# A change to a kernel

A Trainium2 kernel in raw Bass. Each change is traced through the code before it is run; then its result is given, and at the end why.

## The inputs

From the reference program:

~~~python
D_MODEL = 1024
BATCH = 1
SEQ = 256
DEPTH = 2
F32 = jnp.float32
PLE_DIM = 256
EPS = 1e-6
NEG = -1e30
TINY = 1e-30
SSD_W = D_MODEL
SSD_HEAD_DIM = 64
SSD_H = SSD_W // SSD_HEAD_DIM
SSD_G = 2
SSD_HG = SSD_H // SSD_G
SSD_N = 128
SSD_CONV = 5
SSD_XBC = SSD_W + 2 * SSD_G * SSD_N
SSD_CHUNK = 64
HG_W = D_MODEL
HG_HEAD_DIM = 128
HG_H = HG_W // HG_HEAD_DIM
HG_CHUNK = 16
ML_W = D_MODEL
ML_HEAD_DIM = 128
ML_H = ML_W // ML_HEAD_DIM
ML_CHUNK = 64
N_BRANCH = 3
D_FF = 2816
FFN_CONV = 3
IN_SIZES = (SSD_W, SSD_XBC, 2 * SSD_H,
            HG_W, 2 * HG_W, HG_W, HG_W,
            ML_W, ML_W, ML_W, 2 * ML_H, 2 * ML_H, ML_W,
            N_BRANCH * D_MODEL)
N_IN = sum(IN_SIZES)
DEPTH_2 = 1
MIX_WIDTH = D_MODEL
ATTN_WIDTH = MIX_WIDTH // 2
POOL_WIDTH = MIX_WIDTH - ATTN_WIDTH
N_DIFF_HEADS = 4
DIFF_HEAD_DIM = ATTN_WIDTH // (2 * N_DIFF_HEADS)
DIFF_VALUE_DIM = 2 * DIFF_HEAD_DIM
ROT_DIM = DIFF_HEAD_DIM // 4
ROPE_THETA = 500000.0
Q_BLOCK = 128
TOP_K_IN_GROUP = 2
def setup_inputs(seed=0):
    out = dict(first_inputs(seed))
    for name, value in second_inputs(seed + 1).items():
        if name != "x":
            out[name + "_2"] = value
    return out
def setup_inputs(seed=0):
    import zlib
    import numpy as np
    out = dict(_drawn_inputs(seed))
    spreads = {}
    factors = {'ssd_d': 6.849,
     'ssd_norm_g': 3.826,
     'hg_lb_raw': 5.278,
     'hg_norm_g': 6.539,
     'ml_i_bias': 8.0,
     'ml_norm_g': 7.413,
     'norm_ffn_g': 2.998,
     'ffn_conv_b': 3.005,
     'norm1_g_2': 8.0,
     'lambda_q1_2': 8.0,
     'lambda_k1_2': 8.0,
     'lambda_q2_2': 3.501,
     'lambda_k2_2': 8.0,
     'subln_g_2': 8.0,
     'pool_scale_2': 4.29,
     'norm2_g_2': 6.824,
     'b_router_group_2': 8.0,
     'b_router_expert_2': 8.0,
     'final_g_2': 2.957}
    for name, (base, spread) in spreads.items():
        noise = np.random.default_rng([zlib.crc32(name.encode()), seed]).standard_normal(out[name].shape)
        drawn = base * np.exp(spread * noise) if base else spread * noise
        out[name] = jnp.asarray(drawn.astype(out[name].dtype))
    for name, factor in factors.items():
        out[name] = (out[name] * factor).astype(out[name].dtype)
    return out
~~~

## The kernel

This version passes the check below. Parts that the changes do not touch are left out, as marked.

~~~python
from contextlib import ExitStack
import numpy as np
import concourse.bass as bass
from concourse import mybir
F32 = mybir.dt.float32
U32 = mybir.dt.uint32
F32R = mybir.dt.float32r
I32 = mybir.dt.int32
ONE_BITS = 0x3F800000
ALU = mybir.AluOpType
ACT = mybir.ActivationFunctionType
AX_X = mybir.AxisListType.X
P = 128
D = 1024
S = 256
KC = D // P
T = S // P
DEPTH = 2
# ... lines 19 to 33 left out
GBANKS = 3
# ... lines 35 to 42 left out
UNITS = len(KINDS)
# ... lines 44 to 78 left out
USE, USES = bank_uses()
# ... lines 80 to 104 left out
GROUPS, PER_GROUP = 4, 8
EXPERTS = GROUPS * PER_GROUP
# ... lines 107 to 113 left out
ROUTER = WOUT2 + 4
MOE = ROUTER + 1
# ... lines 116 to 124 left out
SLOTS = 32
# ... lines 126 to 182 left out
    def __init__(self, sem, per_layer, credit=0):
        self.sem, self.per, self.credit = sem, per_layer, credit
    def at(self, lay, n):
        return lay * self.per + (self.credit + n)
class Steps:
    def __init__(self, eng, sem):
        self.eng, self.sem, self.n = eng, sem, 0
    def done(self, ins):
        ins.then_inc(self.sem, 1)
        self.n += 1
    def wait(self, back=0):
        self.eng.wait_ge(self.sem, self.n - back)
def program(nc, stream, par_d, con_d, x_d, par2_d, con2_d, out, upto=None):
    ctx = ExitStack()
    with ctx:
        def sb(name, shape, dt=F32):
            return ctx.enter_context(nc.sbuf_tensor(name, shape, dt))
        def sem(name):
            return ctx.enter_context(nc.semaphore(name))
        with nc.sbuf_tensor("ring", [P, RING, UNIT], F32) as ring, nc.sbuf_tensor("arena", [P, 130, S], F32) as arena:
            pass
        ring_r = sb("ring_r", [P, RING, UNIT], F32R)
        as_r, at = {}, 0
# ... lines 206 to 211 left out
        with nc.sbuf_tensor("u", [P, KC, S], F32) as u:
# ... lines 213 to 215 left out
        with nc.sbuf_tensor("place_of_parameters", [P, UNIT], F32) as par_place:
# ... lines 217 to 219 left out
        with nc.sbuf_tensor("place_of_rows", [P, UNIT], F32) as rows_place:
# ... lines 221 to 231 left out
        rstd = sb("rstd", [P, 2, 2, S])
        small = sb("small", [P, 256])
        rowt = sb("rowt", [EXPERTS, S])
        mod = sb("mod", [P, 80])
        eps = sb("eps", [P, 1])
        path = sb("path", [P, 1])
        def chunks(at, n):
            return arena[:, at:at + n, :]
# ... lines 240 to 244 left out
        def flat(at, n):
            return arena[:, at:at + n, :].rearrange("p c s -> p (c s)")
# ... lines 247 to 255 left out
        HID, FT, PLE, PLG = 8, (98, 100), 42, 50
# ... lines 257 to 263 left out
        PADA, PADB, EA, WA, WAT, RD = 28, 33, (38, 42), (46, 48), (50, 52), 54
        HIDE, UAGAIN, ROW = (0, 4), 8, 128
# ... lines 266 to 276 stand in the diff
        ident = con[:, CON["ident"]:CON["ident"] + P]
        ones = con[:, CON["ones"]:CON["ones"] + P]
        mtmp = arena[0:8, XTOK:XTOK + 6, :].rearrange("p (i d) s -> p i d s", d=2)
        rtmp = arena[0:96, XTOK + 6:XTOK + 8, :]
# ... lines 281 to 292 left out
        def high_at(n):
# ... lines 294 to 298 left out
                return WSCAN[i]
            i -= len(SCAN)
# ... lines 301 to 306 stand in the diff
            return chunks_r(at, 16).rearrange("p (d h) s -> p d (h s)", d=2)[:, :, 0:4 * S]
        def scan_u(k, n):
# ... lines 309 to 323 left out
        def p2(name, i=0, n=1):
            at = PAR2[name]
            return flat(PAR2_AT, 3)[:, at + i:at + i + n]
# ... lines 327 to 329 left out
        par_in, con_in, stored = sem("par_landed"), sem("ones_landed"), sem("stored")
# ... lines 331 to 334 left out
        unit_done = signal("unit_done", UNITS)
        freed = [signal(f"bank{i}_read", USES_PER_BANK) for i in range(GBANKS)]
        center = signal("center_taps_done", 6 + 22)
        sq_ready = signal("squares_ready", 8)
        ss_ready = signal("square_sums_ready", 2)
        rs_ready = signal("rstd_ready", 2)
        u_ready = signal("u_ready", 16)
        ur_ready = signal("u_scaled_by_rstd", 4)
# ... lines 343 to 420 left out
        h_new = signal("h_sums_ready", 4)
# ... lines 422 to 425 left out
        rope_mm, rope_ok = sem("rope_turned"), sem("rope_done")
        v2T, v2T_cp = sem("v2_transposed"), sem("v2_copied")
        sc_ok, sc_max, sc_exp, w2_ok = sem("scores_ready"), sem("score_maxima"), sem("score_exps"), sem("diff_weights_ready")
        w2T, w2T_cp, o2_ok = sem("diff_weights_transposed"), sem("diff_weights_copied"), sem("diff_sums")
        o2_sq, o2_ss, o2_rs, o2_fin = sem("diff_squares"), sem("diff_square_sums"), sem("diff_rstd"), sem("diff_out")
        pool_d, pool_mm, pool_fin = sem("pool_means"), sem("pool_products"), sem("pool_out")
        r_sh, r_exp, r_w, r_T, r_wT = (sem(f"route_{n}") for n in
                                             ("shifted", "exps", "weights", "transposed", "rows"))
        wb_mm, wb_free = sem("expert_row_spread"), sem("expert_up_read")
        e4_freed = sem("expert_bank3_read")
        gate_ok, hide_ok, y2_fin = sem("expert_gate"), sem("expert_hidden"), sem("x_final")
        utT, utT_cp = sem("u_transposed"), sem("u_by_token_copied")
# ... lines 438 to 442 left out
        ye_cp, wn_cp, s_sum = sem("slot_outputs_copied"), sem("slot_weights_copied"), sem("slots_summed")
        B2 = DEPTH * UNITS
        def done2(m):
            return unit_done.sem, B2 + m + 1
# ... lines 447 to 611 left out
        for at, n in enumerate(tail):
# ... lines 613 to 626 left out
        n_layers = DEPTH if second else 1
# ... lines 628 to 630 left out
        in_order = [m for k, n in sched for m in
                    ([n] if k in ("unit", "products") else [ADA1 + 2 * n, ADA1 + 2 * n + 1] if k == "ada" else [])]
# ... lines 633 to 643 stand in the diff
        @block.sync
        def _(sp):
            total = n_units if upto and not second else B2 + MOE
            sp.dma_start(con[:, 0:2 * P], con_d[:, 0:2 * P]).then_inc(con_in, 16)
            for n in range(RING):
                if n == 0:
                    sp.wait_ge(x_in[1], 16)
                part = KC * 96 if n == 0 else UNIT
                sp.dma_start(ring[:, n, 0:part], stream[n][:, 0:part]).then_inc(landed[n], 16)
            sp.dma_start(con[:, 2 * P:NKEPT], con_d[:, 2 * P:NKEPT]).then_inc(con_rest, 16)
            sp.dma_start(con_layers[:], con_d[:, NKEPT:NCON]).then_inc(con_rest, 16)
            looped = min(total, B2) // RING
            with sp.Fori(1, looped) as i:
                for r in range(RING):
                    sp.wait_ge(unit_done.sem, i * RING + (r - RING + 1))
                    sp.dma_start(ring[:, r, :], stream[i * RING + r]).then_inc(landed[r], 16)
# ... lines 660 to 678 left out
            if second:
# ... lines 680 to 688 left out
                sp.wait_ge(*done2(ROUTER))
                expert_unit(18)
                sp.wait_ge(utT, 4)
                expert_unit(19)
                for n in range(PLACES, 2 * PLACES):
                    sp.wait_ge(*done2(MOE + n - PLACES))
                    sp.dma_start(e_slot(n), stream[B2 + MOE + n]).then_inc(e_sem(n), 16)
                again = PLACES + E_ONCE
                rounds, rest = divmod(EXPERTS * 6 - 2 * PLACES, ERING)
                with sp.Fori(1, rounds + 1) as i:
                    for r in range(ERING):
                        sp.wait_ge(unit_done.sem, i * ERING + (B2 + MOE + again + r - ERING + 1))
                        sp.dma_start(e_slot(again + r), stream[i * ERING + (B2 + MOE + again + r)]).then_inc(e_landed[r], 16)
                for r in range(rest):
                    n = again + (rounds + 1) * ERING + r
# ... lines 704 to 712 stand in the diff
            pool.dma_start(mod[:, 64:72], par2_d[:, PAR2["c"]:PAR2["c"] + 8]).then_inc(par2_in, 16)
            for lay in range(n_layers):
# ... lines 715 to 724 left out
                for k in range(SSD_H):
                    if k >= 4:
                        pool.wait_ge(arg_ok.sem, arg_ok.at(lay, k - 3))
                    pool.dma_start(flat(SPREAD[k % 4], 2), rows_d[k:k + 1].broadcast_to([P, 2 * S])).then_inc(bc_in[k % 4], 16)
# ... lines 729 to 740 left out
        def _(pe):
# ... lines 742 to 747 left out
            def unit(lay, n):
# ... lines 749 to 771 left out
                bank = G[use % GBANKS]
# ... lines 773 to 1076 left out
            def norm2(n, pieces=range(4)):
                for j in pieces:
                    norm_sum(DEPTH, 4 * (n - 1), j)
# ... lines 1080 to 1244 left out
            for i in range(T):
                o = A[0][:, i * 64:i * 64 + 36]
                for k in range(KC):
                    if i == 0:
                        pe.wait_ge(u_ready.sem, u_ready.at(DEPTH, 2 * KC + k + 1))
                    for g in QUARTERS:
                        pe.matmul(o[g:g + 32], u[:, k, i * P + g:i * P + g + 32], w[:, k, 0:36], start=(k == 0), stop=False,
                                  skip_group_check=True)
                mm = pe.matmul(o, con[0:1, CON["ones"]:CON["ones"] + P], p2("b_route", 0, 36)[0:1], start=False, stop=True,
                               skip_group_check=True)
            mm.then_inc(unit_done.sem, 1)
            for q in range(4):
# ... lines 1257 to 1262 stand in the diff
                for j in range(T):
                    for g in QUARTERS:
                        pe.matmul(A[0][g:g + 32, 256 + 32 * i:288 + 32 * i], cn("fw", j * S + i * P + g, j * S + i * P + g + 32),
                                  member[:, j], start=(j == 0), stop=(j == T - 1), skip_group_check=True)
            for j in range(T):
                for g in QUARTERS:
# ... lines 1269 to 1287 stand in the diff
                    mm = pe.transpose(A[1][0:32, i * P:(i + 1) * P], small[:, 128 + 32 * i:160 + 32 * i], ident)
                mm.then_inc(r_T, 1)
# ... lines 1290 to 1295 left out
                with pe.Fori(0, (EXPERTS - 6) // 2) as i:
                    for a in range(2):
# ... lines 1298 to 1303 stand in the diff
                    pe.wait_ge(x_cp, q)
                for c in range(KC):
                    for i in range(T):
                        for g in QUARTERS:
                            mm = pe.matmul(G[1][g:g + 32, c * 2 * SLOTS:(c + 1) * 2 * SLOTS],
                                           utok[:, i, c * P + g:c * P + g + 32], pick2[:, i, :],
                                           start=(i == 0), stop=(i == T - 1), skip_group_check=True)
                mm.then_inc(x_mm, 1)
            def slot_gate_up(i, c):
# ... lines 1313 to 1318 left out
                for j in range(4):
# ... lines 1320 to 1322 left out
                    for k in range(2):
                        for g in QUARTERS:
                            mm = pe.matmul(G[0][g:g + 32, 0:S], xe[:, 2 * j + k, a * SLOTS:(a + 1) * SLOTS],
                                           w[:, k, g * 8:g * 8 + S], start=(j == k == 0), stop=(j == 3 and k == 1),
                                           skip_group_check=True)
# ... lines 1328 to 1343 left out
            def slot_down(i, c):
                r = i * 2
                pe.wait_ge(ht_cp, r + (c + 1))
                if c or not isinstance(r, int):
                    pe.wait_ge(ye_cp, r + c)
                for j in range(2):
# ... lines 1350 to 1352 left out
                    for k in range(2):
                        for g in QUARTERS:
                            mm = pe.matmul(G[2][g:g + 32, 0:S], hte[:, k, j, :],
                                           w[:, k, g * 8:g * 8 + S], start=(j == k == 0), stop=(j == 1 and k == 1),
                                           skip_group_check=True)
                    mm.then_inc(unit_done.sem, 1)
            def slot_sum(i, c):
# ... lines 1360 to 1371 stand in the diff
                pick_tokens(picks)
                slot_turn(i, c)
                slot_sum(i, c - 1)
                slot_down(i, c)
                slot_gate_up(i, c + 2)
                slot_turn(i, c + 1)
# ... lines 1378 to 1384 stand in the diff
                slot_turn(0, 0)
                pick_tokens(1)
# ... lines 1387 to 1392 stand in the diff
                with pe.Fori(0, PAIRS - 3) as i:
                    slot_pair(i, 4, i + 3)
                slot_gate_up(0, EXPERTS - 1)
                slot_turn(0, EXPERTS - 2)
                slot_sum(0, EXPERTS - 3)
                slot_down(0, EXPERTS - 2)
                slot_turn(0, EXPERTS - 1)
                slot_sum(0, EXPERTS - 2)
                slot_down(0, EXPERTS - 1)
                slot_sum(0, EXPERTS - 1)
            def moe_units(first, e_gate, e_down, start):
# ... lines 1404 to 1410 left out
                for j in range(4) if e_gate is not None else ():
# ... lines 1412 to 1414 left out
                    for b in range(4):
                        for c in range(2):
                            for k in range(2):
                                mm = pe.matmul(E4[b][:, c * S:(c + 1) * S], w[:, k, c * 512 + b * P:c * 512 + (b + 1) * P],
                                               arena[:, UAGAIN + 2 * j + k, :], start=(j == c == k == 0), stop=(j == 3 and k == 1),
                                               skip_group_check=True)
# ... lines 1421 to 1426 left out
                for j in range(2):
# ... lines 1428 to 1430 left out
                    for ch in range(KC):
                        for k in range(2):
                            mm = pe.matmul(A[ch // 2][:, ch % 2 * S:ch % 2 * S + S], w[:, k, ch * P:(ch + 1) * P],
                                           arena[:, HIDE[par_e] + 2 * j + k, :],
                                           start=(start and ch % 2 == 0 and j == k == 0),
                                           stop=False, skip_group_check=True)
                    mm.then_inc(unit_done.sem, 1)
                    n += 1
            pe.wait_ge(path_ok, 1)
            some_over = pe.value_load(path[0:1, 0:1].bitcast(I32), min_val=0, max_val=ONE_BITS)
            with pe.If(some_over == 0):
# ... lines 1442 to 1448 stand in the diff
            def unit(lay, n):
                kind, j = KINDS[n], n - OF[KINDS[n]]
# ... lines 1451 to 1453 left out
                act.wait_ge(unit_done.sem, unit_done.at(lay, POS[n] + 1))
                if kind == "hi":
                    for i in range(T):
                        use = USE[n - 1 + i]
                        act.activation(hvtok[:, i, j // 2 * 512:j // 2 * 512 + 512], G[use % GBANKS][:, :], ACT.Copy)\
                            .then_inc(freed[use % GBANKS].sem, 1)
# ... lines 1460 to 1472 left out
                bank, f = G[USE[n] % GBANKS], freed[USE[n] % GBANKS]
                if kind == "rows":
                    act.activation(rows[:, :], bank[0:96, 0:S], ACT.Identity, bias=pc("row_b")[0:96]).then_inc(f.sem, 1)
                elif kind in ("xbc", "up"):
# ... lines 1477 to 1479 left out
                    for c in range(2):
# ... lines 1481 to 1484 left out
                        a = act.activation(arena[:, dst, :], bank[:, c * S:(c + 1) * S], ACT.Identity,
                                           scale=pc(wn, ch * width + width // 2), bias=pc(bn, ch))
# ... lines 1487 to 1498 left out
            def prime():
                act.preload_act_table_set("natural_log_exp_and_others")
# ... lines 1501 to 1512 left out
            def item(kind, k, lay):
# ... lines 1514 to 1600 left out
                elif kind == "ssd_log":
                    act.wait_ge(yss.sem, yss.at(lay, 1))
                    act.activation(rstd[:, 0].rearrange("p a s -> p (a s)"), A[0][:, :], ACT.Ln, scale=2.0 / D,
                                   bias=eps[:, 0:1]).then_inc(yln.sem, 1)
                elif kind == "ssd_root":
                    act.wait_ge(yln.sem, yln.at(lay, 1))
                    act.activation(rstd[:, 1].rearrange("p a s -> p (a s)"), rstd[:, 0].rearrange("p a s -> p (a s)"), ACT.Exp,
                                   scale=-0.5).then_inc(yrs.sem, 1)
# ... lines 1609 to 1656 left out
                elif kind in ("split", "hi"):
# ... lines 1658 to 1663 left out
                    elif k == OF["gh"] + 1:
                        act.wait_ge(unit_done.sem, unit_done.at(lay, POS[OF["bs"] + 6] + 1))
                    elif k == OF["gh"] + 3:
                        act.wait_ge(yh_fin.sem, yh_fin.at(lay, 1))
                    elif k == OF["up"]:
                        act.wait_ge(unit_done.sem, unit_done.at(lay, POS[last("bh")] + 1))
                    act.activation(high(k), scan_high_or_low(k, ring[:, POS[k] % RING, :]), ACT.Copy).then_inc(whi_ok.sem, 1)
                elif kind == "u_high":
                    act.wait_ge(hqk.sem, hqk.at(lay, 9))
                    for j in range(4):
                        act.activation(scan_u(2 * j, 2).rearrange("p c s -> p (c s)"), u[:, 2 * j:2 * j + 2, :].rearrange("p c s -> p (c s)"),
                                       ACT.Copy).then_inc(uhi_ok.sem, 1)
                elif kind == "hsplit":
                    act.wait_ge(hid_ok.sem, hid_ok.at(lay, k + 1))
                    act.activation(flat_r(HIDHI + k, 1), arena[:, HID + k, :], ACT.Copy)\
                        .then_inc(hhi_ok.sem, 1)
                elif kind == "hid":
                    act.wait_ge(*evac(lay, OF["up"] + k))
# ... lines 1682 to 1696 stand in the diff
                act.wait_ge(ss_ready.sem, ss_ready.at(DEPTH, n))
                rstd_of(A[4][:, 0:S], rstd[:, 0, 0, :], rstd[:, 1, 0, :], D, rs_ready)
            def modulate2(n):
                for c in range(KC if n == 2 else 6):
                    act.wait_ge(ur_ready.sem, ur_ready.at(n - 2, c // 2 + 1))
                    scale, shift = ((48, 0), (56, 24))[n - 2]
                    act.activation(u[:, c, :], u[:, c, :], ACT.Identity, scale=mod[:, scale + c:scale + c + 1],
                                   bias=mod[:, shift + c:shift + c + 1]).then_inc(u_ready.sem, 1)
# ... lines 1705 to 1721 left out
            def exps(hd):
# ... lines 1723 to 1725 left out
                for i in range(T):
                    for c in range(2):
                        n = 4 * (hd % 2) + 2 * c + i
                        act.activation(arena[:, EA[hd % 2] + 2 * c + i, :], A[hd % 2 * 2 + c][:, i * S:(i + 1) * S], ACT.Exp,
                                       scale=HD2 ** -0.5, bias=small[:, 8 + n:9 + n],
                                       accum_out=small[:, 16 + n:17 + n]).then_inc(sc_exp, 1)
# ... lines 1732 to 1762 left out
            act.activation(flat(SQ, 4), flat(O2, 4), ACT.Square).then_inc(o2_sq, 1)
            prime()
            act.wait_ge(o2_ss, 1)
            for n in range(2):
                a = act.activation(flat(RD + 2 * n, 2), A[2 + n][:, :], ACT.Ln, scale=1.0 / P, bias=eps[:, 0:1])
            st.done(a)
            st.wait()
            for n in range(2):
                act.activation(flat(RD + 2 * n, 2), flat(RD + 2 * n, 2), ACT.Exp, scale=-0.5).then_inc(o2_rs, 1)
            norm2(3)
            modulate2(3)
            if upto == "attn":
                return
            act.wait_ge(r_sh, 1)
            act.activation(small[:, 8:16], small[:, 0:8], ACT.Exp).then_inc(r_exp, 1)
            act.wait_ge(r_sh, 2)
            act.activation(small[:, 18:20], small[:, 16:18], ACT.Exp).then_inc(r_exp, 1)
            for q in range(4):
# ... lines 1781 to 1789 stand in the diff
                    act.activation(arena[:, HIDE[0] + j, :], E4[j][:, 0:S], ACT.Silu).then_inc(gate_ok, 1)
                gate_again(0, 1)
# ... lines 1792 to 1797 stand in the diff
                    act.wait_ge(hide_ok, e * 4 + (j + 1))
                    act.activation(arena[:, HIDE[parity] + j, :], E4[j][:, 0:S], ACT.Silu).then_inc(gate_ok, 1)
            def slots_in(q):
                act.wait_ge(x_mm, q + 1)
                act.activation(flat(XE, 2), G[1][:, :], ACT.Copy).then_inc(x_cp, 1)
            def gate(r, c):
                act.wait_ge(unit_done.sem, r * 6 + (B2 + MOE + (6 * c + 2 if c or not isinstance(r, int) else 4)))
# ... lines 1805 to 1839 stand in the diff
            V = nc.vector
            stt, tt, ts = V.scalar_tensor_tensor, V.tensor_tensor, V.tensor_scalar
            def taps(lay, n, width, wn, chans, dsts):
                bank, f = G[USE[n] % GBANKS], freed[USE[n] % GBANKS]
# ... lines 1844 to 1858 left out
            def unit(lay, n):
# ... lines 1860 to 1874 left out
                bank, f = G[USE[n] % GBANKS], freed[USE[n] % GBANKS]
# ... lines 1876 to 1894 left out
            def decay_args(k, lay, e, spread, col, ready):
                w, row = flat(e, 3), flat(spread, 2)
# ... lines 1897 to 1912 left out
            def item(kind, k, lay):
# ... lines 1914 to 2249 left out
                elif kind == "ple_add":
                    dve.wait_ge(*evac(lay, OF["pleg"] + k))
                    dve.wait_ge(ple_cp.sem, ple_cp.at(lay, 1))
                    g = flat(PLG + 2 * k, 2)
                    st.done(tt(g, g, flat(PLE + 2 * k, 2), ALU.mult))
                    st.wait()
                    tt(g, g, h[:, 2 * k:2 * k + 2, :].rearrange("p c s -> p (c s)"), ALU.add).then_inc(h_new.sem, 1)
            def norm2(n, scale, shift):
# ... lines 2258 to 2269 stand in the diff
                        .then_inc(ur_ready.sem, 1)
            V.memset(eps[:], EPS).then_inc(eps_set, 1)
# ... lines 2272 to 2277 left out
            for k in range(PAIRS1):
                dve.wait_ge(*evac(DEPTH - 1, ADA1 + 2 * k))
# ... lines 2280 to 2404 left out
            turned(3)
            for n in (3, 4, 5):
                dve.wait_ge(freed[PAIR_BANK[n][0]].sem, PAIR_BANK[n][1] + 1)
            st.done(stt(mod[:, 56:64], mod[:, 32:40], 1.0, p2("n2_g", 0, 8), ALU.add, ALU.mult))
            for hd in range(HEADS2):
                dve.wait_ge(o2_rs, hd // 2 + 1)
                ins = stt(arena[:, O2 + hd, :], arena[:, O2 + hd, :], mod[:, 73:74], arena[:, RD + hd, :], ALU.mult, ALU.mult)
            ins.then_inc(o2_fin, 1)
            for m in range(WOUT2, ROUTER):
                dve.wait_ge(*done2(m))
                for c in range(2):
                    n = 2 * (m - WOUT2) + c
                    ins = stt(h[:, n, :], OUT_BANK[m - WOUT2][:, c * S:(c + 1) * S], mod[:, 16 + n:17 + n], h[:, n, :], ALU.mult, ALU.add)
                ins.then_inc(h_new.sem, 1)
            norm2(3, 56, 24)
            dve.wait_ge(ur_ready.sem, ur_ready.at(1, 4))
            dve.wait_ge(u_ready.sem, u_ready.at(DEPTH, 2 * KC + 6))
            for c in (6, 7):
                ts(u[:, c, :], u[:, c, :], mod[:, 56 + c:57 + c], mod[:, 24 + c:25 + c], ALU.mult, ALU.add).then_inc(u_ready.sem, 1)
# ... lines 2424 to 2497 left out
            ts(path[:, 0:1], small[:, 36:37], SLOTS + 0.5 if upto != "dense" else 0.5, None, ALU.is_gt).then_inc(path_ok, 1)
            members = flat(MEMBER, 1)[:, 0:64].rearrange("p (i n) -> p i n", i=T)
            op(tt(slot, A[0][:, 256:320].rearrange("p (i n) -> p i n", i=T), members, ALU.mult))
            op(ts(slot, slot, -1.0, None, ALU.add))
            def dense():
# ... lines 2503 to 2506 left out
                with dve.Fori(0, (EXPERTS - 2) // 2) as i:
                    for a in range(2):
# ... lines 2509 to 2514 stand in the diff
                tt(arena[0:32, ROW, :], rowt[:, :], one[:, e, :].broadcast_to([32, S]), ALU.mult).then_inc(r_wT, 1)
# ... lines 2516 to 2528 left out
            def slot_hidden(r, c):
                dve.wait_ge(sg_ok, r + (c + 1))
                if c or not isinstance(r, int):
                    dve.wait_ge(ht_mm, r + c)
                tt(arena[0:64, HSE, :], arena[0:64, SGE, :], G[0][64:128, 0:S], ALU.mult).then_inc(hs_ok, 1)
            def slot_turned(r, c):
                dve.wait_ge(ht_mm, r + (c + 1))
                V.tensor_copy(flat(HTE, 1)[:, 0:4 * SLOTS], A[4][:, 0:4 * SLOTS]).then_inc(ht_cp, 1)
# ... lines 2537 to 2542 stand in the diff
            def pair_picks(q):
                iota = c2("iota", 0, SLOTS).rearrange("p (i e s) -> p i e s", i=1, e=1).broadcast_to(ITEMS)
                at = slots2[:, :, q, :].rearrange("p i (e s) -> p i e s", s=1).broadcast_to(ITEMS)
                if not isinstance(q, int) or q:
                    dve.wait_ge(x_mm, q)
                    dve.wait_ge(pkw_ok, q)
                tt(pick, at, iota, ALU.is_equal).then_inc(pick_ok, 1)
            def pair_weights(q):
                w = w2[:, :, q, :].rearrange("p i (e s) -> p i e s", s=1).broadcast_to(ITEMS)
                dve.wait_ge(pick_ok, q + 1)
                if not isinstance(q, int) or q:
                    dve.wait_ge(ht_mm, q * 2)
                tt(pickw, pick, w, ALU.mult).then_inc(pkw_ok, 1)
            def compact():
                pair_picks(0)
                pair_weights(0)
                pair_picks(1)
                slot_hidden(0, 0)
# ... lines 2561 to 2576 stand in the diff
            with dve.If(some_over == 0):
# ... lines 2578 to 2588 stand in the diff
def units_by_token(w):
    return w.reshape(2, 4, P, 2, 512).transpose(3, 0, 2, 1, 4).reshape(4, P, UNIT)
def by_channel(v):
    return v.reshape(-1, P).T
def layer_units(i, lay, ada):
    sizes = (("z", D), ("xbc", 1536), ("dt", 32), ("hq", D), ("hf", 2 * D), ("hi", D), ("hg", D), ("mq", D), ("mk", D),
             ("mv", D), ("mi", 16), ("mf", 16), ("mo", D), ("gates", 3 * D))
    seg, at = {}, 0
# ... lines 2597 to 2668 left out
def kernel(**inputs):
# ... lines 2670 to 2681 left out
    nc = _bacc.Bacc("TRN2", target_bir_lowering=False, num_devices=1)
    args = [nc.dram_tensor(name, a.shape, F32, kind="ExternalInput").ap() for name, a in arrays.items()]
# ... lines 2684 to 2687 stand in the diff
~~~

## The check

Each version is built for the chip and then run in the instruction-level simulator with its race detector on. The run must end, and the outputs must be finite and agree with the reference within bounds. A version can fail by a data race, a semaphore race, a deadlock, NaN or inf, wrong values, a read of memory that it has not written, or a refusal by the build. The simulator fills memory that was never written with NaN and refuses most reads of bytes that still belong to an earlier tile.

## Change 1, to the kernel above

~~~diff
--- before.py
+++ after.py
@@ -266,11 +266,15 @@
         ADA, ROPE = (60, 62), 104
         LOGITS, ROUTE, MEMBER = 124, 125, 127
         ADA_L = (66, 96, 16)
-        UTOK, XE, SGE, HSE, HTE, YE, PK, PKW, WNOW = 0, 8, 10, 11, 12, 13, 129, 128, (14, 15)
+        UTOK, XE, SGE, HSE, HTE, YE, PICKS, GAIN, WNOW = 0, 8, 10, 11, 12, 13, 129, 128, (14, 15)
         ONCE_AT = {2: 64, 3: 72, 4: 80, 5: 88, 6: 96, 7: 32}
         E_AT = {0: 40, 1: 48, 2: 56, 3: 24, 7: 16, 8: 104, 9: 112}
         E_RING = {4: WOUT2 + 1, 5: WOUT2 + 2, 6: WOUT2 + 3, 10: ROUTER}
         CON2_AT, PAR2_AT = 114, 121
+        with ExitStack() as lower:
+            for i in range(GBANKS):
+                lower.enter_context(nc.psum_tensor(f"bank{i}_below", [P, 512], F32))
+            four = lower.enter_context(nc.psum_tensor("banks_by_token", [P, 4, 512], F32))
         banks = [ctx.enter_context(nc.psum_tensor(f"bank{i}", [P, 512], F32)) for i in range(8)]
         G, A = banks[:GBANKS], banks[GBANKS:]
         E4 = G + [A[4]]
@@ -301,6 +305,8 @@
             return WHI2[i % 3] if i < len(MID) else WHI[(i - len(MID)) % 3]
         def high_before(n):
             return [m for m in SPLIT if m < n and high_at(m) == high_at(n)][-1:]
+        def by_token(t):
+            return four[:, :, t * S:(t + 1) * S]
         def halves(at, b):
             return chunks(at, 16).rearrange("p (d h) s -> p d (h s)", d=2)[:, :, 4 * b * S:4 * (b + 1) * S]
         def halves_r(at):
@@ -633,11 +639,12 @@
         n_units = len(in_order)
         assert in_order == ORDER[:n_units] and (upto and not second or n_units == UNITS)
         utok = flat(UTOK, 8).rearrange("p (i n) -> p i n", i=T)
-        pick, pickw = (flat(at, 1)[:, 0:4 * SLOTS].rearrange("p (i e s) -> p i e s", i=T, e=2) for at in (PK, PKW))
-        pick2 = flat(PK, 1)[:, 0:4 * SLOTS].rearrange("p (i n) -> p i n", i=T)
+        pick, pickw = (flat(PICKS, 1)[:, at:at + 4 * SLOTS].rearrange("p (i e s) -> p i e s", i=T, e=2) for at in (0, 4 * SLOTS))
+        pick2 = flat(PICKS, 1)[:, 0:4 * SLOTS].rearrange("p (i n) -> p i n", i=T)
         xe = flat(XE, 2).rearrange("p (c n) -> p c n", c=KC)
         hte = flat(HTE, 1)[:, 0:4 * SLOTS].rearrange("p (b h s) -> p b h s", b=2, h=2)
         PAIRS = EXPERTS // 2
+        final_gain = rstd[:].rearrange("p a b s -> p (a b s)")
         rows_d = nc.dram_tensor("rows_scratch", (SSD_H + ML_H, 2 * S), F32, kind="Internal").ap()
         block = ctx.enter_context(nc.Block())
         assert 12 == ERING and B2 % RING == 0
@@ -704,9 +711,10 @@
                     sp.wait_ge(*done2(MOE + n - ERING))
                     sp.dma_start(e_slot(n), stream[B2 + MOE + n]).then_inc(e_landed[r], 16)
             if not upto or upto == "dense":
-                for n in range(2):
-                    sp.wait_ge(y2_fin, 5 + n)
-                    sp.dma_start(out[:, n * 4 * S:(n + 1) * 4 * S], flat(4 * n, 4)).then_inc(stored, 16)
+                for n in range(T):
+                    sp.wait_ge(rs_ready.sem, rs_ready.at(DEPTH, 5 + n))
+                    sp.wait_ge(y2_fin, 1 + n)
+                    sp.dma_start(out[:, n * D:(n + 1) * D], flat(UTOK + 4 * n, 4)).then_inc(stored, 16)
                 sp.wait_ge(stored, 32)
         @block.gpsimd
         def _(pool):
@@ -1257,6 +1265,10 @@
                 for c in range(4):
                     mm = pe.transpose(A[1 + q][:, c * P:(c + 1) * P], u[:, q % 2 * 4 + c, q // 2 * P:(q // 2 + 1) * P], ident)
                 mm.then_inc(utT, 1)
+            for c in range(KC):
+                mm = pe.matmul(G[c // 4][:, c % 4 * P:(c % 4 + 1) * P], p2("fin2_g", c).broadcast_to([P, P]), ident,
+                               start=True, stop=True)
+            mm.then_inc(utT, 1)
             pe.wait_ge(r_mem, 1)
             member = flat(MEMBER, 1)[:, 0:64].rearrange("p (i n) -> p i n", i=T)
             for i in range(T):
@@ -1269,19 +1281,30 @@
                     mm = pe.matmul(A[0][g:g + 32, 320:352], ones[:, g:g + 32], member[:, j], start=(j == 0), stop=(j == T - 1),
                                    skip_group_check=True)
             mm.then_inc(r_cum, 1)
+            for c in range(KC):
+                g = c // 2 * 32
+                mm = pe.matmul(G[2][g:g + 32, c % 2 * P:(c % 2 + 1) * P], mod[:, 40 + c:41 + c].broadcast_to([P, 32]), ident,
+                               start=True, stop=True)
+            mm.then_inc(utT, 1)
+            def h_by_token():
+                for t in range(T):
+                    for c in range(KC):
+                        mm = pe.matmul(A[c // 2][:, t * S + c % 2 * P:t * S + (c % 2 + 1) * P], h[:, c, t * P:(t + 1) * P], ident,
+                                       start=(t == 0 and c % 2 == 0), stop=False, skip_group_check=True)
+                return mm
             def spread_row(e):
                 pe.wait_ge(wb_free, e + 1)
                 pe.wait_ge(r_wT, e + 2)
                 pe.matmul(A[4][:, 0:S], ones[0:32, :], arena[0:32, ROW, :], start=True, stop=True).then_inc(wb_mm, 1)
             def dense():
-                pe.wait_ge(utT_cp, 4)
+                pe.wait_ge(utT_cp, 7)
                 for q in range(4):
                     for c in range(2):
                         for i in range(T):
                             mm = pe.transpose(A[1 + q][:, c * S + i * P:c * S + (i + 1) * P],
                                               utok[:, i, (2 * q + c) * P:(2 * q + c + 1) * P], ident)
                     mm.then_inc(utT, 1)
-                pe.wait_ge(utT_cp, 8)
+                pe.wait_ge(utT_cp, 11)
                 moe_units((0, 0), 0, None, False)
                 pe.wait_ge(r_w, 1)
                 for i in range(T):
@@ -1298,6 +1321,8 @@
                         moe_units((i, 34 + 6 * a), i * 2 + (a + 6), (i * 2 + (a + 5), (a + 1) % 2), False)
                         spread_row(i * 2 + (a + 6))
                 moe_units((0, UNITS2 - MOE - 2), None, (EXPERTS - 1, 1), False)
+                pe.wait_ge(h_new.sem, h_new.at(DEPTH, 8))
+                h_by_token().then_inc(ss_ready.sem, 1)
             def pick_tokens(q):
                 pe.wait_ge(pick_ok, q + 1)
                 if not isinstance(q, int) or q:
@@ -1360,12 +1385,11 @@
                 r = i * 2
                 pe.wait_ge(ye_cp, r + (c + 1))
                 pe.wait_ge(wn_cp, r + (c + 1))
-                start = isinstance(r, int) and c == 0
-                for n in range(2):
+                for t in range(T):
                     for g in QUARTERS:
                         row = slice(g, g + 32)
-                        mm = pe.matmul(A[g // 32][:, n * S:n * S + S], flat(YE, 1)[row, n * P:(n + 1) * P],
-                                       arena[row, WNOW[c % 2], :], start=(start and n == 0), stop=False, skip_group_check=True)
+                        mm = pe.matmul(A[g // 32][:, t * S:(t + 1) * S], arena[row, WNOW[c % 2], t * P:(t + 1) * P],
+                                       flat(YE, 1)[row, :], start=False, stop=False, skip_group_check=True)
                 mm.then_inc(s_sum, 1)
             def slot_pair(i, c, picks):
                 slot_gate_up(i, c + 1)
@@ -1378,7 +1402,7 @@
                 slot_sum(i, c)
                 slot_down(i, c + 1)
             def compact():
-                pe.wait_ge(utT_cp, 4)
+                pe.wait_ge(utT_cp, 7)
                 pick_tokens(0)
                 slot_gate_up(0, 0)
                 slot_gate_up(0, 1)
@@ -1387,6 +1411,7 @@
                 slot_down(0, 0)
                 slot_gate_up(0, 2)
                 slot_turn(0, 1)
+                h_by_token()
                 slot_sum(0, 0)
                 slot_down(0, 1)
                 slot_pair(0, 2, 2)
@@ -1442,7 +1467,6 @@
                 compact()
             with pe.Else():
                 dense()
-            norm2(4)
         @block.scalar
         def _(act):
             st = Steps(act, act_step)
@@ -1682,15 +1706,11 @@
                     act.activation(arena[:, FT[k % 2], :], arena[:, FT[k % 2], :], ACT.Silu).then_inc(silu_ok.sem, 1)
             def norm2(n):
                 x = h[:].rearrange("p c s -> p (c s)")
-                if n == 4:
-                    prime()
                 for j in range(4 if n > 1 else 0):
                     if n == 2:
                         act.wait_ge(u_ready.sem, u_ready.at(DEPTH, 2 * j + 2))
                     elif n == 3:
                         act.wait_ge(h_new.sem, h_new.at(DEPTH, j + 1))
-                    elif n == 4:
-                        act.wait_ge(y2_fin, j + 1)
                     if n == 3 and j == 2:
                         prime()
                     act.activation(flat(SQ + 2 * j, 2), x[:, j * 512:(j + 1) * 512], ACT.Square).then_inc(sq_ready.sem, 1)
@@ -1781,9 +1801,15 @@
                 act.wait_ge(utT, q + 1)
                 act.activation(utok[:, q // 2, q % 2 * 512:q % 2 * 512 + 512], A[1 + q][:, :], ACT.Copy)\
                     .then_inc(utT_cp, 1)
+            act.wait_ge(utT, 5)
+            act.wait_ge(ur_ready.sem, ur_ready.at(1, 4))
+            for n in range(2):
+                act.activation(final_gain[:, n * 512:(n + 1) * 512], G[n][:, :], ACT.Copy).then_inc(utT_cp, 1)
+            act.wait_ge(utT, 6)
+            act.activation(flat(GAIN, 1), G[2][:, 0:S], ACT.Copy).then_inc(utT_cp, 1)
             def dense():
                 for q in range(4):
-                    act.wait_ge(utT, 5 + q)
+                    act.wait_ge(utT, 7 + q)
                     act.activation(flat(UAGAIN + 2 * q, 2), A[1 + q][:, :], ACT.Copy).then_inc(utT_cp, 1)
                 act.wait_ge(*done2(MOE + 3))
                 for j in range(4):
@@ -1792,6 +1818,8 @@
                 with act.Fori(0, EXPERTS // 2 - 1) as i:
                     gate_again(i * 2 + 1, 0)
                     gate_again(i * 2 + 2, 1)
+                prime()
+                act.wait_ge(ss_ready.sem, ss_ready.at(DEPTH, 4))
             def gate_again(e, parity):
                 act.wait_ge(unit_done.sem, e * 6 + (B2 + MOE + 8))
                 for j in range(4):
@@ -1805,35 +1833,38 @@
                 if c or not isinstance(r, int):
                     act.wait_ge(hs_ok, r + c)
                 act.activation(arena[0:64, SGE, :], G[0][0:64, 0:S], ACT.Silu).then_inc(sg_ok, 1)
-            def outputs(r, c):
-                act.wait_ge(unit_done.sem, r * 6 + (B2 + MOE + (6 * c + 10 if c < EXPERTS - 1 else 6 * EXPERTS)))
-                if c or not isinstance(r, int):
-                    act.wait_ge(ye_cp, r + c)
-                act.activation(arena[:, YE, :], G[2][:, 0:S], ACT.Copy).then_inc(ye_cp, 1)
             def compact():
                 slots_in(0)
                 gate(0, 0)
                 gate(0, 1)
                 slots_in(1)
-                outputs(0, 0)
                 gate(0, 2)
-                outputs(0, 1)
                 with act.Fori(0, PAIRS - 2) as i:
                     gate(i * 2, 3)
                     slots_in(i + 2)
-                    outputs(i * 2, 2)
                     gate(i * 2, 4)
-                    outputs(i * 2, 3)
                 gate(0, EXPERTS - 1)
-                outputs(0, EXPERTS - 2)
-                outputs(0, EXPERTS - 1)
+                prime()
+                act.wait_ge(s_sum, EXPERTS)
             act.wait_ge(path_ok, 1)
             some_over = act.value_load(path[0:1, 0:1].bitcast(I32), min_val=0, max_val=ONE_BITS)
             with act.If(some_over == 0):
                 compact()
             with act.Else():
                 dense()
-            norm2(4)
+            for t in range(T):
+                ins = act.activation(flat(XE + 4 * t, 4).rearrange("p (q n) -> p q n", q=4), by_token(t), ACT.Square,
+                                     accum_out=small[:, 40 + t:41 + t])
+            st.done(ins)
+            st.wait()
+            st.done(act.activation(small[:, 46:48], small[:, 40:42], ACT.Ln, scale=1.0 / D, bias=eps[:, 0:1]))
+            st.wait()
+            act.activation(small[:, 48:50], small[:, 46:48], ACT.Exp, scale=-0.5).then_inc(rs_ready.sem, 1)
+            act.wait_ge(rs_ready.sem, rs_ready.at(DEPTH, 4))
+            act.wait_ge(sq_ready.sem, sq_ready.at(DEPTH, 8 + 1))
+            for t in range(T):
+                o = flat(UTOK + 4 * t + 2, 2)
+                act.activation(o, o, ACT.Identity, scale=small[:, 48 + t:49 + t]).then_inc(y2_fin, 1)
         @block.vector
         def _(dve):
             st = Steps(dve, dve_step)
@@ -2258,12 +2289,8 @@
                 dve.wait_ge(rs_ready.sem, rs_ready.at(DEPTH, n))
                 if shift is None:
                     for c in range(KC):
-                        ins = stt(h[:, c, :] if n == 1 else arena[:, c, :], (chunks(PLG, KC) if n == 1 else h)[:, c, :], p2(scale, c),
-                                  rstd[:, 1, 0, :], ALU.mult, ALU.mult)
-                        if n == 1:
-                            ins.then_inc(u_ready.sem, 1)
-                        if n != 1 and c in (3, KC - 1):
-                            ins.then_inc(y2_fin, 1)
+                        stt(h[:, c, :], chunks(PLG, KC)[:, c, :], p2(scale, c), rstd[:, 1, 0, :], ALU.mult, ALU.mult)\
+                            .then_inc(u_ready.sem, 1)
                     return
                 for j in range(4):
                     tt(u[:, 2 * j:2 * j + 2, :], h[:, 2 * j:2 * j + 2, :], rstd[:, 1, 0:1, :].broadcast_to([P, 2, S]), ALU.mult)\
@@ -2509,6 +2536,11 @@
                         dve.wait_ge(unit_done.sem, (i * 2 + a) * 6 + (B2 + MOE + 10))
                         hidden(i * 2 + (a + 2), a)
                 dve.wait_ge(*done2(UNITS2 - 1))
+                for c in range(KC):
+                    ins = stt(h[:, c, :], A[c // 2][:, c % 2 * S:c % 2 * S + S], mod[:, 40 + c:41 + c], h[:, c, :], ALU.mult, ALU.add)
+                    if c % 2:
+                        ins.then_inc(h_new.sem, 1)
+                dve.wait_ge(ss_ready.sem, ss_ready.at(DEPTH, 4))
             def hidden(e, parity):
                 one = ident[0:32, 0:32].rearrange("p (e o) -> p e o", o=1)
                 dve.wait_ge(r_wT, e + 1)
@@ -2537,6 +2569,11 @@
                 if c >= 2 or not isinstance(r, int):
                     dve.wait_ge(s_sum, r + (c - 1))
                 V.tensor_copy(arena[:, WNOW[c % 2], :], A[4][:, S:2 * S]).then_inc(wn_cp, 1)
+            def outputs(r, c):
+                dve.wait_ge(unit_done.sem, r * 6 + (B2 + MOE + (6 * c + 10 if c < EXPERTS - 1 else 6 * EXPERTS)))
+                if not c and isinstance(r, int):
+                    dve.wait_ge(utT_cp, 7)
+                tt(arena[:, YE, :], G[2][:, 0:S], arena[:, GAIN, :], ALU.mult).then_inc(ye_cp, 1)
             slots2 = slot.rearrange("p i (q e) -> p i q e", e=2)
             w2 = small[:, 128:192].rearrange("p (i q e) -> p i q e", i=T, e=2)
             ITEMS = [P, T, 2, SLOTS]
@@ -2561,16 +2598,20 @@
                 for e in range(2):
                     slot_turned(0, e)
                     slot_hidden(0, e + 1)
+                    outputs(0, e)
                 with dve.Fori(0, PAIRS - 2) as i:
                     pair_weights(i + 1)
                     pair_picks(i + 2)
                     for a in range(2):
                         slot_turned(i * 2, 2 + a)
                         slot_hidden(i * 2, 3 + a)
+                        outputs(i * 2, 2 + a)
                 pair_weights(PAIRS - 1)
                 slot_turned(0, EXPERTS - 2)
                 slot_hidden(0, EXPERTS - 1)
+                outputs(0, EXPERTS - 2)
                 slot_turned(0, EXPERTS - 1)
+                outputs(0, EXPERTS - 1)
                 dve.wait_ge(s_sum, EXPERTS)
             dve.wait_ge(path_ok, 1)
             some_over = dve.value_load(path[0:1, 0:1].bitcast(I32), min_val=0, max_val=ONE_BITS)
@@ -2578,11 +2619,15 @@
                 compact()
             with dve.Else():
                 dense()
-            for c in range(KC):
-                ins = stt(h[:, c, :], A[c // 2][:, c % 2 * S:c % 2 * S + S], mod[:, 40 + c:41 + c], h[:, c, :], ALU.mult, ALU.add)
-                if c % 2:
-                    ins.then_inc(y2_fin, 1)
-            norm2(4, "fin2_g", None)
+            for t in range(T):
+                ins = tt(flat(UTOK + 4 * t, 4).rearrange("p (q n) -> p q n", q=4), by_token(t),
+                         final_gain.rearrange("p (q n) -> p q n", q=4), ALU.mult)
+            ins.then_inc(sq_ready.sem, 1)
+            dve.wait_ge(sq_ready.sem, sq_ready.at(DEPTH, 8 + 1))
+            dve.wait_ge(rs_ready.sem, rs_ready.at(DEPTH, 4))
+            for t in range(T):
+                o = flat(UTOK + 4 * t, 2)
+                ts(o, o, small[:, 48 + t:49 + t], None, ALU.mult).then_inc(rs_ready.sem, 1)
 def units(w):
     n = w.shape[1]
     return w.reshape(KC, P, n // UC, UC).transpose(2, 1, 0, 3).reshape(n // UC, P, UNIT)
@@ -2684,4 +2729,4 @@
     out = nc.dram_tensor("out", (P, KC * S), F32, kind="ExternalOutput").ap()
     program(nc, *args, out)
     r = _run(nc, [arrays], core_ids=[0])
-    return r.results[0]["out"].reshape(P, KC, S).transpose(2, 1, 0).reshape(1, S, D)
+    return r.results[0]["out"].reshape(P, T, D).transpose(1, 0, 2).reshape(1, S, D)
~~~

### Trace

1. The diff, in order.
 - Constants: PK/PKW become PICKS=129 and GAIN=128. Three `bank{i}_below` tensors and `four` [P,4,512] are allocated, released, then re-covered by `banks`.
 - `by_token(t)` is a view of `four`.
 - `pick`/`pickw` become the two halves of arena[129]; `final_gain` is all of `rstd`.
 - sync: stores token-major, waiting on `rs_ready` and `y2_fin`.
 - PE: fin2_g spread into G[0], G[1]; `mod[:, 40+c]` spread into G[2]; `h_by_token` into A[0..3]; utT/utT_cp counts change; `slot_sum` swaps operands; `norm2(4)` goes.
 - ACT: copies of the gains, `outputs` removed, a new tail (squares, Ln, Exp, scaling).
 - DVE: `outputs` with GAIN, h update only in `dense`, a new tail.
 - Host: output reshape.

2. Aliasing of `four`. Three 2 KiB banks below it put `four` at banks 3 to 6, which are then A[0..3]. The same release-and-recover form stands in `with nc.sbuf_tensor("ring"...) ...: pass`. Column t*256 of bank q is `four[:, q, t*S]`, so the view matches A[q][:, t*S:...].

3. Is the layout right? `h_by_token` computes h-chunk.T @ ident into A[c//2] at t*S + (c%2)*128. Channel d = 256q + column, tokens on partitions. `slot_down` puts weight columns 256q.. on partitions 32q.., so YE row quarter q holds channels 256q+n. `slot_sum` contracts 32 slots: WNOW[row, t*P..] (M=128) against YE[row, :] (N=256) into A[q]. Channels agree. The store writes out[p, t*1024+d], and the host's reshape(P,T,D).transpose(1,0,2) undoes it. Values hold.

4. Accumulation bits. `start=(t == 0 and c % 2 == 0)` clears each of A[0..3] once; the Trainium skill's PSUM page says later matmuls then overwrite where the bit is clear and add where it is set. c odd and t=1 overwrite, then `slot_sum` with start=False adds. `h_by_token` stands before `slot_sum(0, 0)`. Each row tile goes to its own bank. Closed.

5. Gains. `p2("fin2_g", c).broadcast_to([P, P])` against ident gives out[m,n]=g[n]; G[0] and G[1] hold 1024 channels. `mod[:, 40+c]` with M=32 into G[2][32*(c//2)..] gives the same quarter layout as YE. Repeated start=True on disjoint columns clears bits only, not data. utT: 4, 5, 6, then 7 to 10 in dense, where ACT waits 7+q. utT_cp: 4+2+1=7, dense 11. PE waits 7 before G[0..2] are reused. The counts agree.

6. Is `rstd` overwritten while DVE reads it? ACT waits `ur_ready.at(1, 4)`, the fourth product of norm 3, which is the last printed reader. Closed. GAIN shares arena[128] with ROW, used only in dense, where the transposes that feed the rows come after PE's utT_cp 11. That closes too, as far as the printed lines go.

7. `outputs` on DVE: first wait for c=0 is 6*0+10: two gate_ups of 4 and one down of 2, ten. For the last, 6*32=192. It no longer waits on its own YE, but unit_done of down(c) follows slot_sum(c-1) on PE, and matmuls complete in program order, so YE's reader is done. In the DVE order, outputs(0,0) stands after slot_hidden(0,1), which needs sg_ok 2 from gate(0,1); PE's gate_up(0,1) precedes. No cycle appears.

8. Regions of the tail. After `compact`, squares go to arena 8..15 over XE, YE, HTE and WNOW, after `s_sum` 32 on ACT; products go to 0..7 over utok, after the same count on DVE. Both are free then.

9. The tail's counters. Norms in the DEPTH slot: PE uses `norm_sum(DEPTH, 4 * (n - 1), j)`, so norm n owns squares 4(n-1)+1 .. 4n. Norm 2's base of 4 requires four earlier increments for norm 1 (its ACT loop is zero long, the producer is in omitted lines), and norm 3's base is 8. ACT's loop for n=3 gives four increments, counts 9..12. PE must have them before `ss_ready.at(DEPTH, 3)`, on which norm 3's rstd rests. `rs_ready` after three norms is 3; ACT's Exp makes 4 and DVE's two scalings 5 and 6, matching `rs_ready.at(DEPTH, 5 + n)` in sync. So that counter is consistent.

10. Now `sq_ready`. DVE's product does `ins.then_inc(sq_ready.sem, 1)`, taking it from DEPTH*8+12 to DEPTH*8+13, that is 16+12=28 to 29 with credit 0. Both tails wait `sq_ready.at(DEPTH, 8 + 1)`, which is 25. Does anything make 25 the product's count? Norm 3's first square already brings 25, and all four are present before the router. The wait is therefore already met before the product is issued.

11. Does another line order the product before its in-place readers? On DVE, `ts(o, o, small[:, 48 + t...])` reads and rewrites arena 4t..4t+1, written by the `tt` just ahead. Its other wait, `rs_ready.at(DEPTH, 4)`, comes from ACT's Exp, whose chain starts at `s_sum` (in `dense`, at `ss_ready`) and does not include DVE's product. The Vector engine page of the Trainium skill says that a same-engine read-after-write is not made safe by the drain; no wait here counts the `tt`. On ACT, `act.activation(o, o, ACT.Identity, ...)` touches arena 4t+2..4t+3, which DVE writes; ACT has only its own Exp count and the stale 25. Nothing orders DVE's write before ACT's read and write. A value taken early would be utok data, so wrong numbers are also possible, but the missing order is there on every schedule.

12. A second place: ACT's Square and DVE's `tt` both read `by_token(t)`, banks A[0..3], with nothing between them; both are released by `s_sum` 32 in `compact` and by `ss_ready.at(DEPTH, 4)` in `dense`. The Trainium skill's PSUM page counts two reading engines on one bank and quadrant as a collision. Whether the simulator checks read against read is not shown; the fault in step 11 does not depend on it.

13. Weighing: layouts, banks, gains and expert-loop counts close. The tail's `8 + 1` waits are met by norm 3's squares, leaving DVE's products unordered against scaling on both engines. No earlier hang or build refusal was found. The forecast is a data race over arena 0..7, on either path.

Verdict before the run: it fails with a data race (chance of passing: 4 in 100).

### Result

The version read memory that it had not written, or went out of bounds.

~~~text
RuntimeError: Attempt to read data for psum tensor banks_by_token (id: 4) accessed memory that's potentially conflicting with
  - bank3 (line 278, 
~~~

## Trying a fix

The message refuses a read made through `banks_by_token`, the tensor `four`, because those bytes belong to `bank3`. With `GBANKS = 3`, `A[0]` is `bank3`, and `h_by_token` and `slot_sum` write it under that name. Both tails read it through `by_token(t)`, a view of the released `four`. The addresses agree, as trace step 2 found, but the owner does not. The repair must give writer and reader one tensor. Making `A[0]` to `A[3]` slices of a live `four` keeps the tail's wide reads. Behind it stands the stale `sq_ready` wait of step 11. All six increments of `y2_fin` in the base kernel are printed, so it offers an exact count for the products. Waiting on it before ACT's Square also separates the two bank readers of step 12.

~~~diff
--- before.py
+++ after.py
@@ -272,9 +272,8 @@
         E_RING = {4: WOUT2 + 1, 5: WOUT2 + 2, 6: WOUT2 + 3, 10: ROUTER}
         CON2_AT, PAR2_AT = 114, 121
-        with ExitStack() as lower:
-            for i in range(GBANKS):
-                lower.enter_context(nc.psum_tensor(f"bank{i}_below", [P, 512], F32))
-            four = lower.enter_context(nc.psum_tensor("banks_by_token", [P, 4, 512], F32))
-        banks = [ctx.enter_context(nc.psum_tensor(f"bank{i}", [P, 512], F32)) for i in range(8)]
+        banks = [ctx.enter_context(nc.psum_tensor(f"bank{i}", [P, 512], F32)) for i in range(GBANKS)]
+        four = ctx.enter_context(nc.psum_tensor("banks_by_token", [P, 4, 512], F32))
+        banks += [four[:, q, :] for q in range(4)]
+        banks.append(ctx.enter_context(nc.psum_tensor("bank7", [P, 512], F32)))
         G, A = banks[:GBANKS], banks[GBANKS:]
         E4 = G + [A[4]]
@@ -714,5 +713,5 @@
                 for n in range(T):
                     sp.wait_ge(rs_ready.sem, rs_ready.at(DEPTH, 5 + n))
-                    sp.wait_ge(y2_fin, 1 + n)
+                    sp.wait_ge(y2_fin, 2 + n)
                     sp.dma_start(out[:, n * D:(n + 1) * D], flat(UTOK + 4 * n, 4)).then_inc(stored, 16)
                 sp.wait_ge(stored, 32)
@@ -1853,4 +1852,5 @@
             with act.Else():
                 dense()
+            act.wait_ge(y2_fin, 1)
             for t in range(T):
                 ins = act.activation(flat(XE + 4 * t, 4).rearrange("p (q n) -> p q n", q=4), by_token(t), ACT.Square,
@@ -1862,5 +1862,4 @@
             act.activation(small[:, 48:50], small[:, 46:48], ACT.Exp, scale=-0.5).then_inc(rs_ready.sem, 1)
             act.wait_ge(rs_ready.sem, rs_ready.at(DEPTH, 4))
-            act.wait_ge(sq_ready.sem, sq_ready.at(DEPTH, 8 + 1))
             for t in range(T):
                 o = flat(UTOK + 4 * t + 2, 2)
@@ -2623,6 +2622,6 @@
                 ins = tt(flat(UTOK + 4 * t, 4).rearrange("p (q n) -> p q n", q=4), by_token(t),
                          final_gain.rearrange("p (q n) -> p q n", q=4), ALU.mult)
-            ins.then_inc(sq_ready.sem, 1)
-            dve.wait_ge(sq_ready.sem, sq_ready.at(DEPTH, 8 + 1))
+            ins.then_inc(y2_fin, 1)
+            dve.wait_ge(y2_fin, 1)
             dve.wait_ge(rs_ready.sem, rs_ready.at(DEPTH, 4))
             for t in range(T):
~~~

Bank accesses through `A[0]` to `A[3]` and `by_token` now share one owner, and three, four and one banks still total eight. `y2_fin` goes to 1 with DVE's products and to 2 and 3 with ACT's scalings, which matches the store's `2 + n`. DVE's products need nothing from ACT's tail, so no cycle appears. The risks are a left-out line that needs a tensor rather than a slice, and an unseen bank or arena hazard in the new code. Chance of passing: 72 in 100.

The patched version passed the check.

The run confirms that one owner for the four banks removes the refused read; the patched version was not run on a chip. No run tested the `y2_fin` hunks alone, so they are not proven. By the code they order the products before both scalings. ACT's Square now waits for all of DVE's products. Each of these instructions reads all four banks through `by_token(t)`, so as they are written no read of one engine may overlap a read of the other, and the wait keeps them apart.

## Why change 1 failed

The rule comes from the message and the check's statement that most reads of bytes still belonging to an earlier tile are refused: outside the few reads that the simulator lets pass, bytes must be read through the tensor that they were written through. Before the change the final update read the sums as `A[c // 2][:, c % 2 * S:c % 2 * S + S]`, the names under which PE had written them.

For this fault only the checker objects: both names reach the same PSUM bytes, and `s_sum` or `ss_ready` orders the writes before the reads. The failing version was not run on a chip, and its unordered tail is a separate hazard there.

The trace in hindsight. Step 2 went wrong in taking this likeness as a licence: "The same release-and-recover form stands in `with nc.sbuf_tensor("ring"...) ...: pass`." Correct addresses were taken as permission to read. The ring's printed uses differ: `sp.dma_start(ring[:, n, 0:part], ...)` writes and `ring[:, POS[k] % RING, :]` reads under one name. Asking who writes `four` under that name gives nobody in the printed code.

Steps 10 and 11 found a real second fault in the code. The refused read ended the run, so step 13's ranking put the wrong fault first. In the patched version DVE's products bring `y2_fin` to 1, and both engines wait for that count before they scale.

Step 12's pairing is absent there too, because ACT's Square also stands behind that wait. Whether the checker would have reported either hazard was not run.

To carry over. When a change adds a second tensor name over released memory, check that the bytes read through that name were written through it; matching addresses do not satisfy this checker.
